# A change to a kernel

A Trainium2 kernel in raw Bass. Each change is traced through the code before it is run; then its result is given, and at the end why.

## The inputs

From the reference program:

~~~python
D_MODEL = 1024
BATCH = 1
SEQ = 2048
DEPTH = 1
HEAD_DIM = 64
N_HEADS_A = 8
N_HEADS_B = 8
WIDTH_A = N_HEADS_A * HEAD_DIM
WIDTH_B = N_HEADS_B * HEAD_DIM
MIX_WIDTH = WIDTH_A + WIDTH_B
IN_SIZES = (WIDTH_A, WIDTH_A, WIDTH_A, WIDTH_B, WIDTH_B, WIDTH_B, MIX_WIDTH)
IN_COLS = sum(IN_SIZES)
DILATED_CONFIGS = ((128, 1), (512, 4), (2048, 16))
BLK = 128
N_BUCKETS = 32
MAX_DISTANCE = 2048
LN_EPS = 1e-5
DEEPNORM_ALPHA = (2.0 * DEPTH) ** 0.25
DEEPNORM_BETA = (8.0 * DEPTH) ** -0.25
kernel_name = "hybrid_dilated_stickbreaking_deepnorm"
_drawn_inputs = setup_inputs
def setup_inputs(seed: int = 0) -> dict:
    key = jax.random.key(seed)
    ks = jax.random.split(key, 10)
    x = jax.random.normal(ks[0], (BATCH, SEQ, D_MODEL), jnp.float32)
    ln0_g = 1.0 + 0.02 * jax.random.normal(ks[1], (D_MODEL,), jnp.float32)
    ln0_b = 0.02 * jax.random.normal(ks[2], (D_MODEL,), jnp.float32)
    col_scale = np.ones((IN_COLS,), np.float32)
    offs = np.concatenate([[0], np.cumsum(IN_SIZES)])
    col_scale[offs[2]:offs[3]] = DEEPNORM_BETA
    col_scale[offs[5]:offs[6]] = DEEPNORM_BETA
    w_in = (jax.random.normal(ks[3], (DEPTH, D_MODEL, IN_COLS), jnp.float32)
            * (D_MODEL ** -0.5) * jnp.asarray(col_scale))
    w_out = (jax.random.normal(ks[4], (DEPTH, MIX_WIDTH, D_MODEL), jnp.float32)
             * (MIX_WIDTH ** -0.5) * DEEPNORM_BETA)
    b_out = 0.02 * jax.random.normal(ks[5], (DEPTH, D_MODEL), jnp.float32)
    ln_g = 1.0 + 0.02 * jax.random.normal(ks[6], (DEPTH, D_MODEL), jnp.float32)
    ln_b = 0.02 * jax.random.normal(ks[7], (DEPTH, D_MODEL), jnp.float32)
    rel_bias = 0.5 * jax.random.normal(ks[8], (N_BUCKETS, N_HEADS_A), jnp.float32)
    return {"x": x, "ln0_g": ln0_g, "ln0_b": ln0_b, "w_in": w_in, "w_out": w_out,
            "b_out": b_out, "ln_g": ln_g, "ln_b": ln_b, "rel_bias": rel_bias}
def setup_inputs(seed=0):
    import zlib
    import numpy as np
    out = dict(_drawn_inputs(seed))
    spreads = {}
    factors = {'ln0_b': 2.73, 'b_out': 3.228, 'ln_g': 2.74, 'ln_b': 2.868, 'rel_bias': 8.0}
    for name, (base, spread) in spreads.items():
        noise = np.random.default_rng([zlib.crc32(name.encode()), seed]).standard_normal(out[name].shape)
        drawn = base * np.exp(spread * noise) if base else spread * noise
        out[name] = __import__('jax').numpy.asarray(drawn.astype(out[name].dtype))
    for name, factor in factors.items():
        out[name] = (out[name] * factor).astype(out[name].dtype)
    return out
~~~

## The kernel

This version passes the check below. Parts that the changes do not touch are left out, as marked.

~~~python
from contextlib import ExitStack
import numpy as np
import concourse.bass as bass
from concourse import mybir
F32 = mybir.dt.float32
F32R = mybir.dt.float32r
ALU = mybir.AluOpType
ACT = mybir.ActivationFunctionType
T = 2048
D = 1024
DH = 64
HEADS = 8
WIDTH = HEADS * DH
IN_COLS = 6 * WIDTH + 2 * WIDTH
GATE_COL = 6 * WIDTH
P = 128
KD = D // P
TB = T // P
CH = 512
NCH = T // CH
QB = CH // P
DILATIONS = (1, 4, 16)
BAND = 128
N_BUCKETS = 32
MAX_DISTANCE = 2048
TOE = 3 * P
MASKED = -1e30
EPS = 1e-5
ALPHA = 2.0 ** 0.25
SCALE = DH ** -0.5
ROW = DH + 2
def at(it, per_turn, n):
    return it * per_turn + n
# ... lines 34 to 67 left out
class Memory:
    def __init__(self, nc, stack):
        self.nc, self.stack = nc, stack
    def sb(self, name, shape, dtype=F32):
        return self.stack.enter_context(self.nc.sbuf_tensor(name, shape, dtype))
    def ps(self, name, shape=(P, CH)):
        return self.stack.enter_context(self.nc.psum_tensor(name, list(shape), F32))
    def ring(self, name, n, shape, dtype=F32):
        return [self.sb(f"{name}{i}", shape, dtype) for i in range(n)]
    def banks(self, name, n):
        return [self.ps(f"{name}{i}") for i in range(n)]
    def sems(self, name, n):
        return [self.sem(f"{name}{i}") for i in range(n)]
    def sem(self, name):
        return self.stack.enter_context(self.nc.semaphore(name))
SEGMENTS = (("qk", 3 * WIDTH, 2 * WIDTH, 8), ("vb", 5 * WIDTH, 0, 4), ("va", 2 * WIDTH, 0, 4),
# ... lines 84 to 86 left out
def front_phase(nc, x, w_tiles, ln_g, ln_b, rel_bias, onehot, toe_d, qk_hi_d, qk_lo_d, gate_d, va_d, dv_d,
                vend_d, ident, mv, rstd, h_hi, h_lo):
    LEAD = 3
    STEPS = NCH * KD
    X_SLOTS, W_SLOTS, ST_SLOTS, ACC_SLOTS, T_SLOTS, V_SLOTS = 8, 3, 2, 4, 2, 2
    GROUPS = [(t, ch) for ch in range(NCH) for t in range(LEAD)]
    GROUPS += [(t, ch) for t in range(LEAD, W_TILES) for ch in range(NCH)]
    MAIN = LEAD * NCH
# ... lines 95 to 107 left out
    with ExitStack() as stack:
        m = Memory(nc, stack)
        x_sb = m.ring("x_sb", X_SLOTS, [P, D])
        stats = m.ring("stats", 2, [P, 12])
        neg_half = m.sb("neg_half", [P, 1])
        g_col = m.sb("g_col", [P, KD])
        b_col = m.sb("b_col", [P, KD])
        rb = m.sb("rb", [N_BUCKETS + 1, HEADS])
        w_raw = m.sb("w_raw", [P, KD, P])
        w_hi = m.ring("w_hi", W_SLOTS, [P, KD, P], F32R)
        w_lo = m.ring("w_lo", W_SLOTS, [P, KD, P], F32R)
        st = m.ring("st", ST_SLOTS, [P, 2 * CH])
        vt = m.ring("vt", 2, [P, CH + 2])
        tin = m.ring("tin", 2, [P, CH])
        vend = m.sb("vend", [P, 4, 2, TB])
        vend_t = m.sb("vend_t", [2 * TB, CH])
# ... lines 124 to 137 stand in the diff
        vt_done, tin_done, vtp_done = m.sem("vt_done"), m.sem("tin_done"), m.sem("vtp_done")
        vend_hi, vend_done, vend_tp, vend_copied = (m.sem("vend_hi"), m.sem("vend_done"), m.sem("vend_tp"),
                                                    m.sem("vend_copied"))
        vend_stored = m.sem("vend_stored")
        st_stored = m.sems("st_stored", ST_SLOTS)
# ... lines 143 to 148 stand in the diff
                if n >= X_SLOTS:
                    sp.wait_ge(tp_done, KD * ((n - X_SLOTS) // QB + 1))
# ... lines 151 to 159 stand in the diff
                cols = slice(ch * CH, (ch + 1) * CH)
                sp.wait_ge(second_done, n + 1)
                done = st_stored[n % ST_SLOTS]
                hi, lo = st[n % ST_SLOTS][:, 0:CH], st[n % ST_SLOTS][:, CH:2 * CH]
                if kind == "qk":
                    sp.dma_start(qk_hi_d[row:row + P, cols], hi).then_inc(done, 16)
                    sp.dma_start(qk_lo_d[row:row + P, cols], lo).then_inc(done, 16)
                elif kind == "gate":
                    sp.dma_start(gate_d[row:row + P, cols], lo).then_inc(done, 16)
                elif kind == "vb":
                    sp.dma_start(dv_d[cols, 2 * j:2 * j + 2, :].rearrange("(b p) h x -> p b (h x)", p=P),
                                 st[n % ST_SLOTS][:].rearrange("p (b y) -> p b y", b=QB)).then_inc(done, 16)
                else:
                    src = st[n % ST_SLOTS][:].rearrange("p (b h x) -> p b h x", b=QB, h=2)
                    for hh in range(2):
                        sp.dma_start(va_d[2 * j + hh, cols, :, :].rearrange("(b p) a d -> p b (a d)", p=P),
# ... lines 176 to 198 stand in the diff
                    for n in range(QB * (g + 1), QB * (g + 2)):
                        load_x(n)
                for n in range(LEAD * (g - 1), LEAD * g):
                    store(n)
            for n in range(LEAD * (NCH - 1), LEAD * NCH):
# ... lines 204 to 209 stand in the diff
                    store(n - 1)
                if n == VB_LAST + 3:
                    sp.wait_ge(vend_copied, 1)
                    for a in range(2):
                        sp.dma_start(vend_d[:, :, a, :],
                                     vend_t[a * TB:(a + 1) * TB, :].rearrange("b (h d) -> b h d", h=HEADS)) \
# ... lines 216 to 221 left out
        def _(pool):
            pool.memset(neg_half[:], -0.5).then_inc(rb_set, 1)
            pool.wait_ge(rb_set, 1)
            pool.memset(rb[:], MASKED).then_inc(rb_set, 1)
            pool.memset(ident[:], 0.0).then_inc(ident_step, 1)
            pool.wait_ge(ident_step, 1)
            pool.affine_select(out=ident[:], in_=ident[:], compare_op=ALU.not_equal, fill=1.0,
                               base=0, pattern=[[-1, P]], channel_multiplier=1) \
                .then_inc(ident_step, 1)
            for n in range(TB):
                pool.wait_ge(mv_done, n + 1)
                pool.tensor_scalar(rstd[:, n:n + 1], mv[:, n, 1:2], EPS, None, ALU.add) \
                    .then_inc(var_done, 1)
# ... lines 235 to 240 stand in the diff
                g, k = divmod(s, KD)
                if k == 0:
                    pe.wait_ge(xh_done, QB * (g + 1))
                if s >= T_SLOTS:
                    pe.wait_ge(lo_done, s - T_SLOTS + 1)
                for j in range(QB):
                    last = pe.transpose(tp[s % T_SLOTS][:, j * P:(j + 1) * P],
                                        x_sb[(QB * g + j) % X_SLOTS][:, k * P:(k + 1) * P], ident[:])
                last.then_inc(tp_done, 1)
            def products(n, k, last_of_group):
                t, ch = GROUPS[n]
                for a, (w, h) in enumerate(((w_hi, h_hi), (w_hi, h_lo), (w_lo, h_hi))):
                    last = pe.matmul(acc[n % ACC_SLOTS][:], w[w_slot(t)][:, k, :], h[ch][:, k, :],
                                     start=(k, a) == (0, 0), stop=(k, a) == (KD - 1, 2))
                if last_of_group:
                    last.then_inc(proj_done, 1)
# ... lines 257 to 263 left out
            def transpose_values(n):
                v = V_INDEX[n]
                pe.wait_ge(tin_done, v + 1)
                if v == 0:
                    pe.wait_ge(toe_out, 3)
# ... lines 269 to 277 left out
            for s in range(STEPS):
                g, k = divmod(s, KD)
                pe.wait_ge(lo_done, s + 1)
                for t in range(LEAD):
                    n = LEAD * g + t
                    if k == 0:
                        if g == 0:
                            pe.wait_ge(w_split, t + 1)
                        if n >= ACC_SLOTS:
                            wait_acc(n - ACC_SLOTS)
# ... lines 288 to 302 stand in the diff
                    pe.wait_ge(w_split, t + 1)
# ... lines 304 to 309 stand in the diff
                    pe.wait_ge(vend_done, 4 * NCH)
                    for j in range(4):
                        last = pe.transpose(tp[0][0:2 * TB, j * P:(j + 1) * P],
                                            vend[:, j, :, :].rearrange("p a b -> p (a b)"), ident[:])
                    last.then_inc(vend_tp, 1)
        @block.scalar
        def _(act):
            with nc.allow_non_contiguous_dma("two short vectors"):
# ... lines 318 to 327 stand in the diff
                act.activation(tp[s % T_SLOTS][:], tp[s % T_SLOTS][:], ACT.Identity,
                               scale=g_col[:, k:k + 1], bias=b_col[:, k:k + 1]).then_inc(full_done, 1)
                act.wait_ge(full_done, s + 1)
                act.activation(h_hi[g][:, k, :], tp[s % T_SLOTS][:], ACT.Copy).then_inc(hi_done, 1)
            def first(n):
# ... lines 333 to 340 stand in the diff
                    dst = st[n % ST_SLOTS][:].bitcast(F32R).rearrange("p (q x) -> p q x", x=2 * DH)
                    src = vtp[v % V_SLOTS][:].rearrange("p (q d) -> p q d", d=DH)
                    act.activation(dst[:, :, 0:DH], src, ACT.Copy).then_inc(first_done, 1)
                    return
                act.wait_ge(proj_done, n + 1)
                hi = st[n % ST_SLOTS][:, 0:CH]
                if kind == "qk":
                    act.activation(hi.bitcast(F32R), acc[n % ACC_SLOTS][:], ACT.Copy).then_inc(first_done, 1)
                else:
                    act.activation(hi, acc[n % ACC_SLOTS][:], ACT.Sigmoid).then_inc(first_done, 1)
# ... lines 351 to 358 stand in the diff
                act.activation(vt[v % 2][:, 1:CH + 1], acc[n % ACC_SLOTS][:], ACT.Copy)
                act.activation(vt[(v + 1) % 2][:, 0:1], acc[n % ACC_SLOTS][:, CH - 1:CH], ACT.Copy) \
                    .then_inc(vt_done, 1)
            high_w(0)
            act.wait_ge(col_loaded, 32)
            for s in range(STEPS):
                g, k = divmod(s, KD)
# ... lines 366 to 376 stand in the diff
            high_w(LEAD)
            for n in range(LEAD * (NCH - 1), LEAD * NCH):
                first(n)
            for n in range(MAIN, len(GROUPS)):
# ... lines 381 to 383 left out
                if KIND[n] == "vb":
                    shifted(n)
                if n - 1 in V_INDEX:
# ... lines 387 to 392 stand in the diff
        @block.vector
        def _(dve):
            def moments(n):
                dve.wait_ge(x_loaded[n % X_SLOTS], 16 * (n // X_SLOTS + 1))
                for half in range(2):
                    last = dve.bn_stats(stats[n % 2][:, 6 * half:6 * half + 6],
# ... lines 399 to 401 left out
                dve.bn_aggr(mv[:, n, :], stats[n % 2][:]).then_inc(mv_done, 1)
            def normalise(n):
                dve.wait_ge(rstd_done, n + 1)
                dve.tensor_scalar(x_sb[n % X_SLOTS][:], x_sb[n % X_SLOTS][:], mv[:, n, 0:1],
# ... lines 406 to 412 stand in the diff
                dve.wait_ge(hi_done, s + 1)
                dve.tensor_tensor(h_lo[g][:, k, :], tp[s % T_SLOTS][:], h_hi[g][:, k, :].bitcast(F32),
                                  ALU.subtract).then_inc(lo_done, 1)
            def second(n):
                kind = KIND[n]
                dve.wait_ge(first_done, n + 1)
                if kind in ("vb", "va"):
                    v = V_INDEX[n]
                    dst = st[n % ST_SLOTS][:].rearrange("p (q x) -> p q x", x=2 * DH)
                    src = vtp[v % V_SLOTS][:].rearrange("p (q d) -> p q d", d=DH)
                    dve.tensor_tensor(dst[:, :, DH:2 * DH].bitcast(F32R), src, dst[:, :, 0:DH],
                                      ALU.subtract).then_inc(second_done, 1)
                    return
                hi, lo = st[n % ST_SLOTS][:, 0:CH], st[n % ST_SLOTS][:, CH:2 * CH]
                if kind == "qk":
                    last = dve.tensor_tensor(lo.bitcast(F32R), acc[n % ACC_SLOTS][:], hi, ALU.subtract)
                else:
                    last = dve.tensor_tensor(lo, acc[n % ACC_SLOTS][:], hi, ALU.mult)
                last.then_inc(second_done, 1)
            def out_of_acc(n):
# ... lines 433 to 440 stand in the diff
                    dve.wait_ge(proj_done, n + 1)
                    dve.tensor_copy(tin[v % 2][:], a[:]).then_inc(tin_done, 1)
                    return
# ... lines 444 to 452 left out
                else:
                    dve.tensor_tensor(tin[v % 2][:], vt[v % 2][:, 0:CH], a[:], ALU.subtract).then_inc(tin_done, 1)
                dve.wait_ge(vend_hi, v + 1)
                dve.tensor_tensor(vend[:, j, 1, ch * QB:(ch + 1) * QB].bitcast(F32R), last_rows, ends,
                                  ALU.subtract).then_inc(vend_done, 1)
# ... lines 458 to 491 left out
class HeadTiles:
    QK_LOADS = 5
    def __init__(self, nc, stack):
# ... lines 495 to 499 left out
        self.qk_loaded, self.bias_loaded = m.sems("a_qk_loaded", 2), m.sems("bias_loaded", 2)
    def qk_pieces(self, qk_hi_d, qk_lo_d, q, k, par, cols=slice(0, T)):
# ... lines 502 to 506 left out
        for dst, src in self.qk_pieces(qk_hi_d, qk_lo_d, head * DH, head * DH + WIDTH, par):
# ... lines 508 to 512 left out
def stick_phase(nc, heads, qk_hi_d, qk_lo_d, gate_d, dv_d, vend_d, toe_d, selector, mask, ident, y_d):
    TURN_HEADS = 2
    TURNS = HEADS // TURN_HEADS
    UNITS = [(par, g, c) for par in range(TURN_HEADS) for g in range(NCH) for c in range(g, -1, -1)]
    STEPS = len(UNITS) * QB
    GROUPS = TURN_HEADS * NCH
    W_SLOTS = 16
    TRANSPOSE_LAG, HIGH_LAG, LOW_LAG, VALUES_LAG = 7, 8, 8, 11
    Q_ROW, K_ROW = 2 * WIDTH, 3 * WIDTH
    with ExitStack() as stack:
# ... lines 523 to 528 left out
        W = m.ring("W", W_SLOTS, [P, CH])
# ... lines 530 to 546 left out
        av_done, low_copied, sum_done, y_done = (m.sem("b_av_done"), m.sem("o_low_copied"),
                                                 m.sem("y_sum_done"), m.sem("b_y_done"))
        QK, V, REST = HeadTiles.QK_LOADS, 2, HeadTiles.QK_LOADS + 1
        block = stack.enter_context(nc.Block())
# ... lines 551 to 586 left out
            def store(it, par, g):
                n = group_index(par, g)
                sp.wait_ge(y_done, 2 + at(it, GROUPS, n + 1))
                sp.dma_start(y_d[bass.ds(at(it, TURN_HEADS, par) * DH + WIDTH, DH), g * CH:(g + 1) * CH],
                             y_out[n % 2][:]).then_inc(y_stored[n % 2], 16)
# ... lines 592 to 613 left out
        def _(pool):
            pool.sem_inc(y_done, 2)
            pool.memset(zeros[:], 0.0).then_inc(pool_zeros_set, 1)
            pool.wait_ge(pool_zeros_set, 1)
            pool.memset(q_lo0[1][DH:P, :].bitcast(F32), 0.0).then_inc(pool_zeros_set, 1)
            pool.wait_ge(pool_zeros_set, 2)
            pool.wait_ge(sel_loaded, 16)
            pool.tensor_copy(sel[:], sel_f[:]).then_inc(sel_done, 1)
            pool.wait_ge(sel_done, 1)
            def apply_gate(it, par, g):
                n = group_index(par, g)
                if g == 0:
                    pool.wait_ge(rest_loaded[par], at(it, 16 * REST, 16 * REST))
                pool.wait_ge(sum_done, 2 + at(it, GROUPS, n + 1))
                pool.wait_ge(y_stored[n % 2], at(it, 16 * GROUPS // 2, 16 * (n // 2 + 1)))
                pool.tensor_tensor(y_out[n % 2][:], y_sum[n % 2][:], gate[par][:, g * CH:(g + 1) * CH],
                                   ALU.mult).then_inc(y_done, 1)
            def turn(it):
                for par in range(TURN_HEADS):
                    for g in range(NCH):
                        apply_gate(it, par, g)
            with pool.Fori(0, TURNS - 1) as it:
                turn(it)
            turn(TURNS - 1)
# ... lines 638 to 778 left out
def dilated_phase(nc, heads, qk_hi_d, qk_lo_d, gate_d, va_d, toe_d, ident, y_d):
    TURN_HEADS = 2
# ... lines 781 to 800 left out
    STEPS = TURN_HEADS * NB
# ... lines 802 to 811 left out
    with ExitStack() as stack:
# ... lines 813 to 841 left out
        sp_passed = m.sem("a_sp_passed")
        passed = m.sem("a_passed")
# ... lines 844 to 851 left out
        block = stack.enter_context(nc.Block())
# ... lines 853 to 1027 left out
        def _(dve):
# ... lines 1029 to 1053 left out
            def add_halves(it, par, bank, b):
                n = par * OBANKS + bank
                dve.wait_ge(low_copied, 2 + at(it, 2 * OBANKS, n + 1))
                src = o_ps[n % 2][:].rearrange("p (i a d) -> p i a d", i=4, a=2)
# ... lines 1058 to 1091 left out
            def merge_last(ch):
# ... lines 1093 to 1097 left out
                for c in range(3):
                    src = rows[1][:, 0, tiles, 0:DH] if c == 0 else moved[:, c - 1, tiles, 0:DH]
                    share = factor[:, c, tiles].unsqueeze(2).broadcast_to([P, 4, DH])
                    dve.tensor_tensor(out if c == 0 else part, src, share, ALU.mult).then_inc(last_step, 1)
# ... lines 1102 to 1135 left out
        def _(pool):
            def merge(it, par):
                h = at(it, 2, par)
                pool.wait_ge(weigh_done, h + 1)
                if par == 0:
                    pool.wait_ge(y_done, at(it, NCH, NCH))
                out = y_pos[:, :, par * DH:(par + 1) * DH]
                for c in range(3):
                    src = rows[par][:, 0, :, 0:DH] if c == 0 else moved[:, c - 1, :, 0:DH]
                    share = factor[:, c, :].unsqueeze(2).broadcast_to([P, TB, DH])
                    if c == 0:
                        pool.tensor_tensor(out, src, share, ALU.mult).then_inc(pool_step, 1)
                    else:
                        pool.tensor_tensor(term[:], src, share, ALU.mult).then_inc(pool_step, 1)
                        pool.wait_ge(pool_step, h * 4 + 2 * c)
                        last = pool.tensor_tensor(out, out, term[:], ALU.add)
                        if c == 1:
                            last.then_inc(pool_step, 1)
                            pool.wait_ge(pool_step, h * 4 + 3)
                        else:
                            last.then_inc(merged, 1)
            pool.sem_inc(merged, 1)
            with pool.Fori(0, PAIRS - 1) as it:
                merge(it, 0)
# ... lines 1160 to 1181 stand in the diff
        b_out_row = m.sb("b_out_row", [P, D])
        g_row, b_row = m.sb("g_row", [P, D]), m.sb("b_row", [P, D])
        stats = m.ring("stats4_", 2, [P, 12])
# ... lines 1185 to 1377 stand in the diff
    qk_lo_d = nc.dram_tensor("qk_lo_d", [4 * WIDTH, T], F32)
    gate_d = nc.dram_tensor("gate_d", [2 * WIDTH, T], F32)
    va_d = nc.dram_tensor("va_d", [HEADS, T, 2, DH], F32)
    dv_d = nc.dram_tensor("dv_d", [T, HEADS, 2 * DH], F32)
    vend_d = nc.dram_tensor("vend_d", [TB, HEADS, 2, DH], F32)
    y_d = nc.dram_tensor("y_d", [2 * WIDTH, T], F32)
    with ExitStack() as stack:
        ident = stack.enter_context(nc.sbuf_tensor("ident", [P, P], F32))
        mv = stack.enter_context(nc.sbuf_tensor("mv", [P, TB, 2], F32))
        rstd = stack.enter_context(nc.sbuf_tensor("rstd", [P, TB], F32))
# ... lines 1388 to 1397 left out
def lay_out(x, w_in):
    w = np.asarray(w_in)[0]
    cols = [w[:, c:c + tiles * P] for _, c, _, tiles in SEGMENTS]
    w = np.concatenate(cols, axis=1).reshape(KD, P, W_TILES, P)
    return np.ascontiguousarray(np.asarray(x)[0]), np.ascontiguousarray(w.transpose(2, 1, 0, 3))
def kernel(x, ln0_g, ln0_b, w_in, w_out, b_out, ln_g, ln_b, rel_bias):
    from concourse import bacc
    from concourse.bass_utils import run_bass_kernel_spmd
    x2, w_tiles = lay_out(x, w_in)
# ... lines 1407 to 1422 left out
~~~

## The check

Each version is built for the chip and then run in the instruction-level simulator with its race detector on. The run must end, and the outputs must be finite and agree with the reference within bounds. A version can fail by a data race, a semaphore race, a deadlock, NaN or inf, wrong values, a read of memory that it has not written, or a refusal by the build. The simulator fills memory that was never written with NaN and refuses most reads of bytes that still belong to an earlier tile.

## Change 1, to the kernel above

~~~diff
--- before.py
+++ after.py
@@ -124,14 +124,16 @@
         tp = m.banks("ln_tp", T_SLOTS)
         acc = m.banks("proj", ACC_SLOTS)
         vtp = m.banks("vtp", V_SLOTS)
+        toe_ps = (vtp[0], vtp[1], tp[0])
         x_loaded = m.sems("x_loaded", X_SLOTS)
-        col_loaded, rb_loaded, oh_loaded = m.sem("col_loaded"), m.sem("rb_loaded"), m.sem("oh_loaded")
+        col_loaded, toe_loaded = m.sem("col_loaded"), m.sem("toe_loaded")
         ident_step, rb_set = m.sem("ident_step"), m.sem("rb_set")
         stats_done, mv_done, var_done, rstd_done = (m.sem("stats_done"), m.sem("mv_done"), m.sem("var_done"),
                                                     m.sem("rstd_done"))
         xh_done, tp_done = m.sem("xh_done"), m.sem("tp_done")
         full_done, hi_done, lo_done = m.sem("h_full_done"), m.sem("h_hi_done"), m.sem("h_lo_done")
         toe_mm, toe_out, toe_stored = m.sem("toe_mm"), m.sem("toe_out"), m.sem("toe_stored")
+        w_first_loaded = m.sems("w_first_loaded", LEAD)
         w_loaded, w_hi_done, w_split = m.sem("w_loaded"), m.sem("w_hi_done"), m.sem("w_split")
         proj_done = m.sem("proj_done")
         first_done, second_done = m.sem("first_done"), m.sem("second_done")
@@ -143,6 +145,10 @@
         block = stack.enter_context(nc.Block())
         def w_slot(t):
             return t % W_SLOTS
+        def raw_of(t):
+            if 0 < t < LEAD:
+                return x_sb[X_SLOTS - LEAD + t][:].rearrange("p (k c) -> p k c", k=KD)
+            return w_raw[:]
         @block.sync
         def _(sp):
             def load_x(n):
@@ -151,9 +157,10 @@
                 sp.dma_start(x_sb[n % X_SLOTS][:], x[n * P:(n + 1) * P, :]) \
                     .then_inc(x_loaded[n % X_SLOTS], 16)
             def load_w(t):
-                if t >= 1:
+                if t >= LEAD:
                     sp.wait_ge(w_split, t)
-                sp.dma_start(w_raw[:], w_tiles[t]).then_inc(w_loaded, 16)
+                done = w_first_loaded[t] if t < LEAD else w_loaded
+                sp.dma_start(raw_of(t), w_tiles[t]).then_inc(done, 16)
             def store(n):
                 t, ch = GROUPS[n]
                 kind, row, j = TILES[t]
@@ -176,23 +183,14 @@
                                      src[:, :, hh, :]).then_inc(done, 16)
             for n in range(4):
                 load_x(n)
-            load_w(0)
+            for t in range(LEAD):
+                load_w(t)
             load_x(4)
             load_x(5)
-            load_w(1)
+            sp.wait_ge(w_split, 2)
             load_x(6)
+            sp.wait_ge(w_split, 3)
             load_x(7)
-            load_w(2)
-            sp.wait_ge(rb_set, 2)
-            sp.dma_start(rb[0:N_BUCKETS, :], rel_bias).then_inc(rb_loaded, 16)
-            for c in range(3):
-                where = vt[c] if c < 2 else tin[0]
-                sp.dma_start(where[0:N_BUCKETS + 1, 0:TOE], onehot[:, c * TOE:(c + 1) * TOE]) \
-                    .then_inc(oh_loaded, 16)
-            for c in range(3):
-                sp.wait_ge(toe_out, c + 1)
-                src = st[c % 2][0:HEADS, (c // 2) * CH:(c // 2) * CH + TOE]
-                sp.dma_start(toe_d[c], src.unsqueeze(1).broadcast_to([HEADS, P, TOE])).then_inc(toe_stored, 16)
             load_w(LEAD)
             for g in range(1, NCH):
                 if g + 1 < NCH:
@@ -204,6 +202,13 @@
                 store(n)
             for n in range(MAIN, len(GROUPS)):
                 t, ch = GROUPS[n]
+                if n == MAIN:
+                    sp.wait_ge(rb_set, 2)
+                    sp.dma_start(rb[0:N_BUCKETS, :], rel_bias).then_inc(toe_loaded, 16)
+                    sp.wait_ge(tp_done, STEPS)
+                    for c in range(3):
+                        sp.dma_start(x_sb[c][0:N_BUCKETS + 1, 0:TOE], onehot[:, c * TOE:(c + 1) * TOE]) \
+                            .then_inc(toe_loaded, 16)
                 if ch == 1 and t + 1 < W_TILES:
                     load_w(t + 1)
                 if n > MAIN:
@@ -235,6 +240,11 @@
                 pool.wait_ge(var_done, n + 1)
                 pool.tensor_tensor(rstd[:, n:n + 1], rstd[:, n:n + 1], neg_half[:], ALU.pow) \
                     .then_inc(rstd_done, 1)
+            pool.wait_ge(toe_out, 3)
+            for c in range(3):
+                src = x_sb[3 + c][0:HEADS, 0:TOE]
+                pool.dma_start(toe_d[c], src.unsqueeze(1).broadcast_to([HEADS, P, TOE])).then_inc(toe_stored, 16)
+            pool.wait_ge(toe_stored, 16 * 3)
         @block.tensor
         def _(pe):
             def transposes(s):
@@ -288,15 +298,6 @@
                     products(n, k, k == KD - 1)
                 if s + T_SLOTS < STEPS:
                     transposes(s + T_SLOTS)
-                if s == 3:
-                    pe.wait_ge(rb_loaded, 16)
-                    pe.wait_ge(oh_loaded, 16 * 3)
-                    for c in range(3):
-                        where = vt[c] if c < 2 else tin[0]
-                        if c == 2:
-                            pe.wait_ge(toe_out, 1)
-                        pe.matmul(vtp[c % 2][0:HEADS, 0:TOE], rb[:], where[0:N_BUCKETS + 1, 0:TOE],
-                                  start=True, stop=True).then_inc(toe_mm, 1)
             for n in range(MAIN, len(GROUPS)):
                 t, ch = GROUPS[n]
                 if ch == 0:
@@ -304,6 +305,11 @@
                 wait_acc(n - ACC_SLOTS)
                 for k in range(KD):
                     products(n, k, k == KD - 1)
+                if n == MAIN + 3:
+                    pe.wait_ge(toe_loaded, 16 * 4)
+                    for c in range(3):
+                        pe.matmul(toe_ps[c][0:HEADS, 0:TOE], rb[:], x_sb[c][0:N_BUCKETS + 1, 0:TOE],
+                                  start=True, stop=True).then_inc(toe_mm, 1)
                 if n - 1 in V_INDEX:
                     transpose_values(n - 1)
                 if n == VB_LAST + 2:
@@ -318,10 +324,13 @@
                 act.dma_start(g_col[:], ln_g.rearrange("(k p) -> p k", p=P)).then_inc(col_loaded, 16)
                 act.dma_start(b_col[:], ln_b.rearrange("(k p) -> p k", p=P)).then_inc(col_loaded, 16)
             def high_w(t):
-                act.wait_ge(w_loaded, 16 * (t + 1))
+                if t < LEAD:
+                    act.wait_ge(w_first_loaded[t], 16)
+                else:
+                    act.wait_ge(w_loaded, 16 * (t - LEAD + 1))
                 if t >= W_SLOTS:
                     act.wait_ge(proj_done, max(n for n, (u, _) in enumerate(GROUPS) if u == t - W_SLOTS) + 1)
-                act.activation(w_hi[w_slot(t)][:], w_raw[:], ACT.Copy).then_inc(w_hi_done, 1)
+                act.activation(w_hi[w_slot(t)][:], raw_of(t), ACT.Copy).then_inc(w_hi_done, 1)
             def normed(s):
                 g, k = divmod(s, KD)
                 act.wait_ge(tp_done, s + 1)
@@ -333,8 +342,6 @@
                 kind = KIND[n]
                 if n >= ST_SLOTS:
                     act.wait_ge(st_stored[n % ST_SLOTS], stored_by(n - ST_SLOTS))
-                else:
-                    act.wait_ge(toe_stored, 16 * 3)
                 if kind in ("vb", "va"):
                     v = V_INDEX[n]
                     act.wait_ge(vtp_done, v + 1)
@@ -351,8 +358,6 @@
             def shifted(n):
                 v = V_INDEX[n]
                 ch = GROUPS[n][1]
-                if v == 0:
-                    act.wait_ge(toe_mm, 3)
                 if v >= 1:
                     act.wait_ge(tin_done, v)
                 act.wait_ge(proj_done, n + 1)
@@ -366,11 +371,6 @@
                 normed(s)
                 if s in (0, 1):
                     high_w(s + 1)
-                if s in (3, 4, 5):
-                    c = s - 3
-                    act.wait_ge(toe_mm, c + 1)
-                    act.activation(st[c % 2][0:HEADS, (c // 2) * CH:(c // 2) * CH + TOE],
-                                   vtp[c % 2][0:HEADS, 0:TOE], ACT.Copy, scale=1.0 / SCALE).then_inc(toe_out, 1)
                 if g > 0 and k == 0:
                     for n in range(LEAD * (g - 1), LEAD * g):
                         first(n)
@@ -387,6 +387,11 @@
                     first(n - 1)
                 if n not in V_INDEX:
                     first(n)
+                if n == MAIN + 3:
+                    act.wait_ge(toe_mm, 3)
+                    for c in range(3):
+                        act.activation(x_sb[3 + c][0:HEADS, 0:TOE], toe_ps[c][0:HEADS, 0:TOE], ACT.Copy,
+                                       scale=1.0 / SCALE).then_inc(toe_out, 1)
                 if n == VB_LAST + 2:
                     act.wait_ge(vend_tp, 1)
                     act.activation(vend_t[:], tp[0][0:2 * TB, :], ACT.Copy).then_inc(vend_copied, 1)
@@ -406,7 +411,7 @@
                                   rstd[:, n:n + 1], ALU.subtract, ALU.mult).then_inc(xh_done, 1)
             def low_w(t):
                 dve.wait_ge(w_hi_done, t + 1)
-                dve.tensor_tensor(w_lo[w_slot(t)][:], w_raw[:], w_hi[w_slot(t)][:].bitcast(F32),
+                dve.tensor_tensor(w_lo[w_slot(t)][:], raw_of(t), w_hi[w_slot(t)][:].bitcast(F32),
                                   ALU.subtract).then_inc(w_split, 1)
             def low_h(s):
                 g, k = divmod(s, KD)
@@ -433,8 +438,6 @@
                 v = V_INDEX[n]
                 t, ch = GROUPS[n]
                 a = acc[n % ACC_SLOTS]
-                if v == 0:
-                    dve.wait_ge(toe_mm, 3)
                 if v >= 2:
                     dve.wait_ge(vtp_done, v - 1)
                 if KIND[n] == "va":
@@ -1160,22 +1163,18 @@
                 merge(it, 1)
             merge(PAIRS - 1, 0)
 def output_phase(nc, x, mv_all, rstd_all, y_d, w_out, ln0_g, ln0_b, b_out, ln_g, ln_b, out):
-    TURN_TILES = 2
-    W_SLOTS = 8
-    TURNS = TB // TURN_TILES
+    SLOTS = 4
     HALVES = D // CH
-    STEPS = TURN_TILES * HALVES
+    RAW = 4
     with ExitStack() as stack:
         m = Memory(nc, stack)
-        wo_raw = m.ring("wo_raw", W_SLOTS, [P, D])
+        wo_raw = m.ring("wo_raw", RAW, [P, D])
         wo_hi = m.sb("wo_hi", [P, KD, D], F32R)
         wo_lo = m.sb("wo_lo", [P, KD, D], F32R)
-        y_sb = m.ring("y_sb", 2, [P, KD, P])
-        y_hi = m.ring("y_hi", 2, [P, KD, P], F32R)
-        y_lo = m.ring("y_lo", 2, [P, KD, P], F32R)
-        x_sb = m.ring("x4_", 2, [P, D])
-        xh = m.ring("xh4_", 2, [P, D])
-        base = m.ring("base", 2, [P, D])
+        y_sb = m.ring("y_sb", SLOTS, [P, KD, P])
+        y_hi = m.ring("y_hi", SLOTS, [P, KD, P], F32R)
+        y_lo = m.ring("y_lo", SLOTS, [P, KD, P], F32R)
+        base = m.ring("base", SLOTS, [P, D])
         u = m.ring("u", 2, [P, D])
         res = m.ring("res", 2, [P, D])
         g_res, b_res = m.sb("g_res", [P, D]), m.sb("b_res", [P, D])
@@ -1185,193 +1184,180 @@
         mv = m.ring("mv4_", 2, [P, 2])
         rstd = m.ring("rstd4_", 2, [P, 1])
         neg_half = m.sb("neg_half4", [P, 1])
-        acc = m.banks("out_ps", STEPS)
-        wo_loaded = m.sems("wo_loaded", W_SLOTS)
-        y_loaded, x_loaded = m.sems("y4_loaded", 2), m.sems("x4_loaded", 2)
+        acc = m.banks("out_ps", SLOTS * HALVES)
+        wo_loaded = m.sems("wo_loaded", RAW)
+        y_loaded, x_loaded = m.sems("y4_loaded", SLOTS), m.sems("x4_loaded", SLOTS)
         res_rows_loaded, out_rows_loaded = m.sem("res_rows_loaded"), m.sem("out_rows_loaded")
         rows_scaled, rows_ready, neg_half_set = m.sem("rows_scaled"), m.sem("rows_ready"), m.sem("neg_half4_set")
         wo_hi_done, wo_split = m.sem("wo_hi_done"), m.sem("wo_split")
         y_hi_done, y_split = m.sem("y_hi_done"), m.sem("y_split")
-        xh_ready = m.sem("xh4_ready")
         base_step, base_done = m.sem("base_step"), m.sem("base_done")
         mm_done, sum_done, stats_done, mv_done = (m.sem("out_mm_done"), m.sem("u_done"),
                                                   m.sem("stats4_done"), m.sem("mv4_done"))
         var_done, rstd_done, norm_step, res_done = (m.sem("var4_done"), m.sem("rstd4_done"),
                                                     m.sem("norm_step"), m.sem("res_done"))
-        passed, pool_passed, sp_passed = m.sem("passed4_"), m.sem("pool_passed4_"), m.sem("sp_passed4_")
         stored = m.sems("out_stored", 2)
         block = stack.enter_context(nc.Block())
         @block.sync
         def _(sp):
-            def load_y(n, j):
-                sp.dma_start(y_sb[j][:], y_d[:, bass.ds(n * P, P)].rearrange("(k p) t -> p k t", p=P)) \
-                    .then_inc(y_loaded[j], 16)
-            def load_x(n, j):
-                sp.dma_start(x_sb[j][:], x[bass.ds(n * P, P), :]).then_inc(x_loaded[j], 16)
-            load_y(0, 0)
-            for k in range(KD):
-                if k >= W_SLOTS:
-                    sp.wait_ge(wo_split, k - W_SLOTS + 1)
-                sp.dma_start(wo_raw[k % W_SLOTS][:], w_out[k * P:(k + 1) * P, :]) \
-                    .then_inc(wo_loaded[k % W_SLOTS], 16)
-            load_y(1, 1)
+            def load_y(n):
+                if n >= SLOTS:
+                    sp.wait_ge(y_split, n - SLOTS + 1)
+                sp.dma_start(y_sb[n % SLOTS][:], y_d[:, n * P:(n + 1) * P].rearrange("(k p) t -> p k t", p=P)) \
+                    .then_inc(y_loaded[n % SLOTS], 16)
+            def load_x(n):
+                if n >= SLOTS:
+                    sp.wait_ge(sum_done, HALVES * (n - SLOTS + 1))
+                sp.dma_start(base[n % SLOTS][:], x[n * P:(n + 1) * P, :]).then_inc(x_loaded[n % SLOTS], 16)
+            def load_wo(k):
+                if k >= RAW:
+                    sp.wait_ge(wo_split, k - RAW + 1)
+                sp.dma_start(wo_raw[k % RAW][:], w_out[k * P:(k + 1) * P, :]).then_inc(wo_loaded[k % RAW], 16)
+            def store(n):
+                sp.wait_ge(res_done, n + 1)
+                sp.dma_start(out[n * P:(n + 1) * P, :], res[n % 2][:]).then_inc(stored[n % 2], 16)
+            load_y(0)
+            load_wo(0)
+            load_y(1)
+            load_wo(1)
+            load_y(2)
+            load_y(3)
+            for k in range(2, KD):
+                load_wo(k)
             for row, src in ((g_res, ln0_g), (b_res, ln0_b), (b_out_row, b_out)):
                 sp.dma_start(row[:], src.partition_broadcast(P)).then_inc(res_rows_loaded, 16)
-            load_x(0, 0)
-            load_x(1, 1)
+            for n in range(SLOTS):
+                load_x(n)
+            for n in range(SLOTS, 2 * SLOTS):
+                load_y(n)
             for row, src in ((g_row, ln_g), (b_row, ln_b)):
                 sp.dma_start(row[:], src.partition_broadcast(P)).then_inc(out_rows_loaded, 16)
-            with sp.Fori(0, TURNS - 1) as it:
-                for j in range(TURN_TILES):
-                    n = at(it, TURN_TILES, j)
-                    sp.wait_ge(y_split, n + 1)
-                    sp.sem_inc(sp_passed, 1)
-                    sp.wait_ge(xh_ready, n + 1)
-                    load_y(n + TURN_TILES, j)
-                    load_x(n + TURN_TILES, j)
+            for n in range(TB):
+                if n + SLOTS < TB:
+                    load_x(n + SLOTS)
+                if n + 2 * SLOTS < TB:
+                    load_y(n + 2 * SLOTS)
+                store(n)
+            for i in range(2):
+                sp.wait_ge(stored[i], 16 * TB // 2)
         @block.gpsimd
         def _(pool):
-            pool.sem_inc(base_done, 2)
             pool.memset(neg_half[:], -0.5).then_inc(neg_half_set, 1)
             pool.wait_ge(neg_half_set, 1)
-            pool.wait_ge(rows_ready, 1)
-            def make_base(it, j):
-                n = at(it, TURN_TILES, j)
-                pool.wait_ge(xh_ready, n + 1)
-                pool.wait_ge(sum_done, at(it, STEPS, 2 * (j + 1)))
-                pool.tensor_tensor(base[j][:], xh[j][:], g_res[:], ALU.mult).then_inc(base_step, 1)
-                pool.wait_ge(base_step, n + 1)
-                pool.tensor_tensor(base[j][:], base[j][:], b_res[:], ALU.add).then_inc(base_done, 1)
-            def make_rstd(it, j):
-                n = at(it, TURN_TILES, j)
+            for n in range(TB):
                 pool.wait_ge(mv_done, n + 1)
-                pool.sem_inc(pool_passed, 1)
-                pool.tensor_scalar(rstd[j][:], mv[j][:, 1:2], EPS, None, ALU.add).then_inc(var_done, 1)
+                pool.tensor_scalar(rstd[n % 2][:], mv[n % 2][:, 1:2], EPS, None, ALU.add).then_inc(var_done, 1)
                 pool.wait_ge(var_done, n + 1)
-                pool.tensor_tensor(rstd[j][:], rstd[j][:], neg_half[:], ALU.pow).then_inc(rstd_done, 1)
-            make_base(0, 0)
-            with pool.Fori(0, TURNS - 1) as it:
-                make_base(it, 1)
-                make_rstd(it, 0)
-                make_base(at(it, 1, 1), 0)
-                make_rstd(it, 1)
-            make_base(TURNS - 1, 1)
-            make_rstd(TURNS - 1, 0)
-            make_rstd(TURNS - 1, 1)
+                pool.tensor_tensor(rstd[n % 2][:], rstd[n % 2][:], neg_half[:], ALU.pow).then_inc(rstd_done, 1)
+        @block.tensor
+        def _(pe):
+            def products(n, k):
+                for half in range(HALVES):
+                    if k == 0 and n >= SLOTS:
+                        pe.wait_ge(sum_done, HALVES * (n - SLOTS) + half + 1)
+                    cols = slice(half * CH, (half + 1) * CH)
+                    for a, (y, w) in enumerate(((y_hi, wo_hi), (y_hi, wo_lo), (y_lo, wo_hi))):
+                        last = pe.matmul(acc[(n % SLOTS) * HALVES + half][:], y[n % SLOTS][:, k, :], w[:, k, cols],
+                                         start=(k, a) == (0, 0), stop=(k, a) == (KD - 1, 2))
+                    if k == KD - 1:
+                        last.then_inc(mm_done, 1)
+            for k in range(KD):
+                pe.wait_ge(wo_split, k + 1)
+                for n in range(SLOTS):
+                    if k == 0:
+                        pe.wait_ge(y_split, n + 1)
+                    products(n, k)
+            for n in range(SLOTS, TB):
+                pe.wait_ge(y_split, n + 1)
+                for k in range(KD):
+                    products(n, k)
         @block.scalar
         def _(act):
             def high_wo(k):
-                act.wait_ge(wo_loaded[k % W_SLOTS], 16 * (k // W_SLOTS + 1))
-                act.activation(wo_hi[:, k, :], wo_raw[k % W_SLOTS][:], ACT.Copy).then_inc(wo_hi_done, 1)
-            def high_y(it, j):
-                n = at(it, TURN_TILES, j)
-                act.wait_ge(y_loaded[j], at(it, 16, 16))
-                act.wait_ge(sum_done, at(it, STEPS, 2 * (j + 1)))
-                act.activation(y_hi[j][:], y_sb[j][:], ACT.Copy).then_inc(y_hi_done, 1)
-            act.sem_inc(stored[0], 16)
-            act.sem_inc(stored[1], 16)
-            high_y(0, 0)
-            for k in range(KD):
+                act.wait_ge(wo_loaded[k % RAW], 16 * (k // RAW + 1))
+                act.activation(wo_hi[:, k, :], wo_raw[k % RAW][:], ACT.Copy).then_inc(wo_hi_done, 1)
+            def high_y(n):
+                act.wait_ge(y_loaded[n % SLOTS], 16 * (n // SLOTS + 1))
+                if n >= SLOTS:
+                    act.wait_ge(mm_done, HALVES * (n - SLOTS + 1))
+                act.activation(y_hi[n % SLOTS][:], y_sb[n % SLOTS][:], ACT.Copy).then_inc(y_hi_done, 1)
+            high_y(0)
+            high_wo(0)
+            high_y(1)
+            high_wo(1)
+            high_y(2)
+            high_y(3)
+            for k in range(2, KD):
                 high_wo(k)
-            high_y(0, 1)
             act.wait_ge(res_rows_loaded, 16 * 3)
             for row in (g_res, b_res):
                 act.activation(row[:], row[:], ACT.Copy, scale=ALPHA).then_inc(rows_scaled, 1)
-            def store(it, j):
-                n = at(it, TURN_TILES, j)
-                act.wait_ge(res_done, n + 1)
-                act.dma_start(out[bass.ds(n * P, P), :], res[j][:]).then_inc(stored[j], 16)
-            with act.Fori(0, TURNS - 1) as it:
-                for j in range(TURN_TILES):
-                    high_y(at(it, 1, 1), j)
-                    store(it, j)
-            for j in range(TURN_TILES):
-                store(TURNS - 1, j)
-            for j in range(TURN_TILES):
-                act.wait_ge(stored[j], 16 + 16 * TURNS)
-        @block.tensor
-        def _(pe):
-            def products(it, j, first):
-                n = at(it, TURN_TILES, j)
-                pe.wait_ge(y_split, n + 1)
-                for half in range(HALVES):
-                    s = j * HALVES + half
-                    pe.wait_ge(sum_done, at(it, STEPS, s + 1))
-                    cols = slice(half * CH, (half + 1) * CH)
-                    for k in range(KD):
-                        if first and half == 0:
-                            pe.wait_ge(wo_split, k + 1)
-                        for a, (y, w) in enumerate(((y_hi, wo_hi), (y_hi, wo_lo), (y_lo, wo_hi))):
-                            last = pe.matmul(acc[s][:], y[j][:, k, :], w[:, k, cols],
-                                             start=(k, a) == (0, 0), stop=(k, a) == (KD - 1, 2))
-                    last.then_inc(mm_done, 1)
-            for j in range(TURN_TILES):
-                products(0, j, j == 0)
-            with pe.Fori(1, TURNS) as it:
-                for j in range(TURN_TILES):
-                    products(it, j, False)
+            for n in range(SLOTS, TB):
+                high_y(n)
         @block.vector
         def _(dve):
-            dve.sem_inc(sum_done, STEPS)
-            def split_y(it, j):
-                n = at(it, TURN_TILES, j)
+            def split_y(n):
                 dve.wait_ge(y_hi_done, n + 1)
-                dve.tensor_tensor(y_lo[j][:], y_sb[j][:], y_hi[j][:].bitcast(F32), ALU.subtract) \
-                    .then_inc(y_split, 1)
-            def normalise_x(it, j):
-                n = at(it, TURN_TILES, j)
-                dve.wait_ge(x_loaded[j], at(it, 16, 16))
+                dve.tensor_tensor(y_lo[n % SLOTS][:], y_sb[n % SLOTS][:], y_hi[n % SLOTS][:].bitcast(F32),
+                                  ALU.subtract).then_inc(y_split, 1)
+            def split_wo(k):
+                dve.wait_ge(wo_hi_done, k + 1)
+                dve.tensor_tensor(wo_lo[:, k, :], wo_raw[k % RAW][:], wo_hi[:, k, :].bitcast(F32),
+                                  ALU.subtract).then_inc(wo_split, 1)
+            def make_base(n):
+                b = base[n % SLOTS]
+                dve.wait_ge(x_loaded[n % SLOTS], 16 * (n // SLOTS + 1))
+                dve.scalar_tensor_tensor(b[:], b[:], mv_all[:, n, 0:1], g_res[:], ALU.subtract, ALU.mult) \
+                    .then_inc(base_step, 1)
+                dve.wait_ge(base_step, n + 1)
+                dve.scalar_tensor_tensor(b[:], b[:], rstd_all[:, n:n + 1], b_res[:], ALU.mult, ALU.add) \
+                    .then_inc(base_done, 1)
+            def add_base(n):
                 dve.wait_ge(base_done, n + 1)
-                dve.tensor_scalar(xh[j][:], x_sb[j][:], mv_all[:, bass.ds(n, 1), 0:1].rearrange("p o a -> p (o a)"),
-                                  rstd_all[:, bass.ds(n, 1)], ALU.subtract, ALU.mult).then_inc(xh_ready, 1)
-            def add_base(it, j):
-                n = at(it, TURN_TILES, j)
-                dve.wait_ge(base_done, 2 + n + 1)
                 for half in range(HALVES):
-                    s = j * HALVES + half
                     cols = slice(half * CH, (half + 1) * CH)
-                    dve.wait_ge(mm_done, at(it, STEPS, s + 1))
-                    dve.tensor_tensor(u[j][:, cols], acc[s][:], base[j][:, cols], ALU.add) \
-                        .then_inc(sum_done, 1)
-                dve.wait_ge(sum_done, STEPS + at(it, STEPS, 2 * (j + 1)))
+                    dve.wait_ge(mm_done, HALVES * n + half + 1)
+                    dve.tensor_tensor(u[n % 2][:, cols], acc[(n % SLOTS) * HALVES + half][:],
+                                      base[n % SLOTS][:, cols], ALU.add).then_inc(sum_done, 1)
                 for half in range(HALVES):
-                    last = dve.bn_stats(stats[j][:, 6 * half:6 * half + 6], u[j][:, half * CH:(half + 1) * CH])
+                    dve.wait_ge(sum_done, HALVES * n + half + 1)
+                    last = dve.bn_stats(stats[n % 2][:, 6 * half:6 * half + 6],
+                                        u[n % 2][:, half * CH:(half + 1) * CH])
                 last.then_inc(stats_done, 1)
                 dve.wait_ge(stats_done, n + 1)
-                dve.sem_inc(passed, 1)
-                dve.bn_aggr(mv[j][:], stats[j][:]).then_inc(mv_done, 1)
-            def normalise(it, j):
-                n = at(it, TURN_TILES, j)
+                dve.bn_aggr(mv[n % 2][:], stats[n % 2][:]).then_inc(mv_done, 1)
+            def normalise(n):
+                r = res[n % 2]
                 dve.wait_ge(rstd_done, n + 1)
-                dve.wait_ge(out_rows_loaded, 16 * 2)
-                dve.tensor_scalar(u[j][:], u[j][:], mv[j][:, 0:1], rstd[j][:], ALU.subtract, ALU.mult) \
+                if n == 0:
+                    dve.wait_ge(out_rows_loaded, 16 * 2)
+                if n >= 2:
+                    dve.wait_ge(stored[n % 2], 16 * (n // 2))
+                dve.scalar_tensor_tensor(r[:], u[n % 2][:], mv[n % 2][:, 0:1], g_row[:], ALU.subtract, ALU.mult) \
                     .then_inc(norm_step, 1)
-                dve.wait_ge(norm_step, at(it, 2 * TURN_TILES, 2 * j + 1))
-                dve.wait_ge(stored[j], at(it, 16, 16))
-                dve.tensor_tensor(res[j][:], u[j][:], g_row[:], ALU.mult).then_inc(norm_step, 1)
-                dve.wait_ge(norm_step, at(it, 2 * TURN_TILES, 2 * j + 2))
-                dve.tensor_tensor(res[j][:], res[j][:], b_row[:], ALU.add).then_inc(res_done, 1)
-            def split_wo(k):
-                dve.wait_ge(wo_hi_done, k + 1)
-                dve.tensor_tensor(wo_lo[:, k, :], wo_raw[k % W_SLOTS][:], wo_hi[:, k, :].bitcast(F32),
-                                  ALU.subtract).then_inc(wo_split, 1)
-            split_y(0, 0)
-            for k in range(KD):
+                dve.wait_ge(norm_step, n + 1)
+                dve.scalar_tensor_tensor(r[:], r[:], rstd[n % 2][:], b_row[:], ALU.mult, ALU.add) \
+                    .then_inc(res_done, 1)
+            split_y(0)
+            split_wo(0)
+            split_y(1)
+            split_wo(1)
+            split_y(2)
+            split_y(3)
+            for k in range(2, KD):
                 split_wo(k)
-            split_y(0, 1)
-            normalise_x(0, 0)
             dve.wait_ge(rows_scaled, 2)
             dve.tensor_tensor(b_res[:], b_res[:], b_out_row[:], ALU.add).then_inc(rows_ready, 1)
-            normalise_x(0, 1)
-            with dve.Fori(0, TURNS - 1) as it:
-                for j in range(TURN_TILES):
-                    add_base(it, j)
-                    normalise_x(at(it, 1, 1), j)
-                    split_y(at(it, 1, 1), j)
-                    normalise(it, j)
-            for j in range(TURN_TILES):
-                add_base(TURNS - 1, j)
-                normalise(TURNS - 1, j)
+            dve.wait_ge(rows_ready, 1)
+            make_base(0)
+            make_base(1)
+            for n in range(TB):
+                add_base(n)
+                if n + 2 < TB:
+                    make_base(n + 2)
+                if n + SLOTS < TB:
+                    split_y(n + SLOTS)
+                normalise(n)
 def build(nc, x, ln0_g, ln0_b, w_tiles, w_out, b_out, ln_g, ln_b, rel_bias, onehot, selector, mask, out):
     toe_d = nc.dram_tensor("toe_d", [3, HEADS, P, TOE], F32)
     qk_hi_d = nc.dram_tensor("qk_hi_d", [4 * WIDTH, T], F32)
~~~

### Trace

1. Inventory, in diff order.
- Front setup: `toe_ps = (vtp[0], vtp[1], tp[0])`; `toe_loaded` replaces `rb_loaded` and `oh_loaded`; three `w_first_loaded` semaphores.
- `raw_of`: weights t=1,2 land in `x_sb[6]`, `x_sb[7]`; t=0 and t>=3 use `w_raw`.
- SP: first three weight loads are early; `load_x(6)`, `load_x(7)` wait on `w_split`; the one-hot loads move to n=MAIN, into `x_sb[0..2]`.
- Pool: stores `toe_d` from `x_sb[3..5]`.
- PE, ACT and DVE: toe work moves to n=MAIN+3; toe waits leave `first`, `shifted` and `out_of_acc`; `high_w` and `low_w` use `raw_of`.
- Output phase: loops unrolled; rings of 4 for y and base, 4 raw weight slots, 8 PSUM banks; DVE makes base with `scalar_tensor_tensor`; SP stores.

2. Early weights. `X_SLOTS - LEAD + t` gives 6 and 7, and [128,1024] viewed as k=8, c=128 matches `w_tiles[t]`. Could `load_x(6)` overwrite weight 1 too soon? `sp.wait_ge(w_split, 2)` needs `low_w(1)`, which itself waited `w_hi_done` 2, so ACT and DVE have both read slot 6. Count 3 covers slot 7. `load_w(3)` waits 3, covering tile 0 in `w_raw`; `load_w(4)` waits 4. `high_w(3)` waits `w_loaded` 16 and `high_w(4)` 32, with loads one at a time.

3. Does SP block in a cycle? `w_split` 2 needs `high_w(1)`, which ACT runs after `normed(0)`; that needs tiles 0..3, already loaded. `high_w(2)` follows `normed(1)`, whose transposes the T_SLOTS lead supplies. DVE's calling order of `moments(6)` and `low_w(1)` is in lines 458 to 491, which are left out. In the printed ACT order `high_w(1)` and `high_w(2)` belong to s=0 and 1; nothing printed puts moments 6 or 7 ahead of `low_w(1)` and `low_w(2)`. This stays a small unknown.

4. One-hot move. At n=MAIN=12, SP waits `rb_set` 2, loads `rb`, then waits `tp_done` 32. All transposes have then read `x_sb`, so slots 0..2 (tiles 8..10) are dead. Four DMAs raise `toe_loaded` to 64 and PE waits exactly 16*4, so no partial count is used. The memset of row 32 in `rb` is ordered through `rb_set` and that DMA.

5. Toe matmuls at n=15 (t=3, ch=3, a qk tile). Are the banks free? PE waited `lo_done` up to 32 in the main loop, so DVE has finished `tp[0]` of s=30. The first use of `vtp` is by `transpose_values`, later, and v==0 waits `toe_out` 3. The vend transpose into `tp[0]` comes later still on PE. Output is 8 by 384 fp32, 1536 bytes, inside one 2 KiB bank.

6. ACT at n=15 runs `first(15)`, then waits `toe_mm` 3. PE issues those after `products(15)`, needing acc 11 and below freed and SP's n=12 loads. SP got there after `store(9..11)`, whose first and second passes precede. No cycle. ACT writes `x_sb[3..5]`, dead since it waited `tp_done` 32 in `normed(31)`. Pool waits `toe_out` 3, issues three DMAs and waits 48, so the buffers outlive the stores. Plain copies may be issued from Pool according to the Trainium skill's page "DMA: Bandwidth & Descriptors"; the dtype is unchanged.

7. Removed toe waits. `st` no longer carries toe rows, so `first(0)` and `first(1)` need no `toe_stored`. `vt` and `tin` no longer hold one-hots, so `toe_mm` 3 has nothing left to guard in `shifted` and `out_of_acc`. The old one-hots filled only 33 partitions, so later reads could not have relied on them as initialisation.

8. Output space in KiB per partition: wo_raw 16, wo_hi and wo_lo 64, y rings 48, base 16, u and res 16, five rows 20: 180, the same as before. `acc` is 8 banks, the whole PSUM; this phase has no other bank in the printed code.

9. Prologue. SP issues y0, wo0, y1, wo1, y2, y3, wo2, wo3; wo4 waits `wo_split` 1 and wo7 waits 4. ACT and DVE use the same y/wo order, all satisfied by issued loads. Then rows, x0..3, and y4..7 on `y_split` 1..4. No dependence on PE appears.

10. PE. For k=0..7 it runs tiles 0..3, so eight groups are open together. Does a `start` clear another group? On trn2 the zero region is one bank by the quadrants written, per the Trainium skill's "PSUM — Partial Sum Buffer"; each group owns its bank. At k=7 `mm_done` rises 1..8 in tile and half order. Tile 4 half 0 waits `sum_done` 1, the read of bank 0; tile 15 half 1 waits 24, which is tile 11 half 1.

11. y rings. `high_y(4)` waits `mm_done` 2, the final reads of tile 0; `split_y(4)` follows via `y_hi_done` 5. `load_y(8)` waits `y_split` 5, after both reads of y4. Counts for slot 0 go 16, 32, 48, with each load ordered after the previous one was consumed.

12. Base ring. `load_x(4)` waits `sum_done` 2, so `add_base(0)` has read slot 0. `make_base` computes (x-mean)*g_res, waits `base_step` n+1, then multiplies by rstd and adds b_res. With g_res = alpha*g and b_res = alpha*b + b_out this equals the old value. `rows_scaled` and `rows_ready` are awaited first. All SBUF tensor inputs start at partition 0, so the different-quadrant hazard does not arise.

13. Cycle test at middle trip n=6. DVE `make_base(8)` needs x8, issued in SP trip 4 after `store(3)`; `normalise(3)` is earlier on DVE. `split_y(10)` needs y10, issued in SP trip 2, and `mm_done` 14, already met by `add_base(6)`. SP trip 0 blocks on `y_split` 5, supplied in DVE trip 0 before `normalise(0)`. At n=15 no further loads occur; SP ends on 128 per `stored`, eight stores of 16.

14. Rings of two. `res[0]` at n=2 waits `stored[0]` 16. `u` of n-2 was read before `norm_step` n-1 was awaited. Could Pool overwrite `rstd[0]` for n=2 while the second operation of `normalise(0)` reads it? Pool waits `mv_done` 3, from a `bn_aggr` far behind that read; the Trainium skill's "TensorE: Matmul & The Clock Gate" calls DVE strict FIFO, and intervening DVE operations have completed through `sum_done` and `stats_done`. `mv` reuse is closed by `rstd_done` for Pool's read and by `norm_step` for DVE's own read, both of which DVE awaited.

15. Values. ((u-mean)*g)*rstd + b reorders only rounding.

16. Weighing: no fault is found. The riskiest new access is weights in `x_sb[6]` and `x_sb[7]`, closed by the `w_split` 2 and 3 waits, with the unseen DVE call order as residual deadlock risk. The forecast is a pass.

Verdict before the run: it passes the check (chance of passing: 85 in 100).

### Result

The version passed the check. It also gave the right result on a Trainium2 chip.

## Why change 1 passed

A near version failed with a semaphore race:

~~~text
SemaphoreRace: Activation (I-4196) waits for semaphore $124 w_loaded >= 16, which can be met by SP (I-56) (incremented it to 16) and also by SP (I-58) (incremented it to 48): on hardware the wait may pass after either.
~~~

From that version to this one:

~~~diff
--- before.py
+++ after.py
@@ -134,4 +134,5 @@
         full_done, hi_done, lo_done = m.sem("h_full_done"), m.sem("h_hi_done"), m.sem("h_lo_done")
         toe_mm, toe_out, toe_stored = m.sem("toe_mm"), m.sem("toe_out"), m.sem("toe_stored")
+        w_first_loaded = m.sems("w_first_loaded", LEAD)
         w_loaded, w_hi_done, w_split = m.sem("w_loaded"), m.sem("w_hi_done"), m.sem("w_split")
         proj_done = m.sem("proj_done")
@@ -159,5 +160,6 @@
                 if t >= LEAD:
                     sp.wait_ge(w_split, t)
-                sp.dma_start(raw_of(t), w_tiles[t]).then_inc(w_loaded, 16)
+                done = w_first_loaded[t] if t < LEAD else w_loaded
+                sp.dma_start(raw_of(t), w_tiles[t]).then_inc(done, 16)
             def store(n):
                 t, ch = GROUPS[n]
@@ -323,5 +325,8 @@
                 act.dma_start(b_col[:], ln_b.rearrange("(k p) -> p k", p=P)).then_inc(col_loaded, 16)
             def high_w(t):
-                act.wait_ge(w_loaded, 16 * (t + 1))
+                if t < LEAD:
+                    act.wait_ge(w_first_loaded[t], 16)
+                else:
+                    act.wait_ge(w_loaded, 16 * (t - LEAD + 1))
                 if t >= W_SLOTS:
                     act.wait_ge(proj_done, max(n for n, (u, _) in enumerate(GROUPS) if u == t - W_SLOTS) + 1)
~~~

The weakest place was the start of the weight loads. `load_w` now holds back only `if t >= LEAD`, so three DMAs are issued without a wait between them. In the kernel before the change, `if t >= 1:` with `sp.wait_ge(w_split, t)` kept one weight load in flight, and a running count on `w_loaded` was sound.

The near version removed that spacing but kept all three loads on `w_loaded`. Its message says that the wait `w_loaded >= 16` can be met by SP I-56 or by SP I-58. These are likely `load_w(0)` and `load_w(2)`, with I-4196 the wait in `high_w(0)`. The deciding rule comes from the message, and the Trainium skill's page "DMA: Bandwidth & Descriptors" agrees: completions of two DMAs in flight on one semaphore can fill the count before the wanted one has landed.

Here `done = w_first_loaded[t] if t < LEAD else w_loaded` gives each early load its own semaphore, and `act.wait_ge(w_first_loaded[t], 16)` can be met only by that load. From t=3 on, `sp.wait_ge(w_split, t)` again spaces the loads, so `16 * (t - LEAD + 1)` counts one at a time. The near version was not run on a chip.

The trace in hindsight. Reached partly for the wrong reason: the forecast rested on slot reuse. Step 2 decided it, closing `x_sb[6]` and `x_sb[7]` through `w_split` 2 and 3 and noting "loads one at a time" for tile 3 onward. No step asked why tiles 0 to 2 need separate semaphores, which is what the near version lacked; step 1 only lists them. Step 11 is false in "Counts for slot 0 go 16, 32, 48": tiles 0, 4, 8 and 12 use slot 0, so the count ends at 64. Step 3 rested on the left-out lines 458 to 491; the pass settles its deadlock doubt.

To carry over. When a change lets several DMAs be in flight where a wait used to space them, check that no wait on a partial count of a shared semaphore leaves out an increment that is ordered neither after the wait nor after the increments it counts; a load with such an increment needs its own semaphore, a wait that orders it, or a wait for the full sum.
